# A change to a kernel

A Trainium2 kernel in raw Bass. Each change is traced through the code before it is run; then its result is given, and at the end why.

## The inputs

From the reference program:

~~~python
D_MODEL = 1024
BATCH = 1
SEQ = 128
DEPTH = 2
DEC_BATCH = 1
DEC_SEQ = 1024
PAST_LEN = 128
GRID_W = 64
N_MIXERS = 2
N_HYENA = (DEPTH + 1) // 2
N_SSD = DEPTH // 2
RMS_EPS = 1e-6
HY_SHORT_W = 3
HY_EMB = 33
HY_BANDS = (HY_EMB - 1) // 2
HY_HIDDEN = 64
HY_SHORT_DECAY_FRAC = 0.3
HY_LONG_DECAY_FRAC = 1.5
HY_DECAY_TARGET = 1e-2
HY_MAX_DECAY = math.log(HY_DECAY_TARGET) / HY_SHORT_DECAY_FRAC
HY_MIN_DECAY = math.log(HY_DECAY_TARGET) / HY_LONG_DECAY_FRAC
SSD_D_INNER = 2 * D_MODEL
SSD_HEAD_DIM = 64
SSD_HEADS = SSD_D_INNER // SSD_HEAD_DIM
SSD_GROUPS = 4
SSD_STATE = 128
SSD_CONV_W = 5
SSD_CHUNK = 128
SSD_XBC = SSD_D_INNER + 2 * SSD_GROUPS * SSD_STATE
SSD_IN = SSD_D_INNER + SSD_XBC + 2 * SSD_HEADS
N_EXPERTS = 16
EXPERT_FF = 1024
EC_FACTOR = 2
kernel_name = 'hybrid_hyena_ssd_expert_choice_dit_step'
~~~

The reference program's inputs, by name, type and shape:

~~~text
x_prompt: float32 [1, 128, 1024]
x_sample: float32 [1, 1024, 1024]
state_ssd: float32 [1, 1, 2, 32, 64, 128]
c: float32 [1, 1024]
c_ctx: float32 [1024]
norm_g: float32 [2, 2, 1024]
ada_w: float32 [2, 1024, 6144]
ada_b: float32 [2, 6144]
hy_in_w: float32 [1, 1024, 3072]
hy_in_b: float32 [1, 3072]
hy_short_w: float32 [1, 3, 3072]
hy_short_b: float32 [1, 3072]
hy_f_w1: float32 [1, 33, 64]
hy_f_b1: float32 [1, 64]
hy_f_w2: float32 [1, 64, 64]
hy_f_b2: float32 [1, 64]
hy_f_w3: float32 [1, 64, 2048]
hy_f_freq: float32 [1, 64]
hy_f_bias: float32 [1, 1024]
hy_out_w: float32 [1, 1024, 1024]
ssd_in_w: float32 [1, 1024, 5184]
ssd_conv_w: float32 [1, 5, 3072]
ssd_conv_b: float32 [1, 3072]
ssd_dt_bias: float32 [1, 2, 32]
ssd_A_log: float32 [1, 2, 32]
ssd_D: float32 [1, 32]
ssd_norm_g: float32 [1, 2048]
ssd_out_w: float32 [1, 2048, 1024]
moe_router: float32 [2, 1024, 16]
moe_w_gate: float32 [2, 16, 1024, 1024]
moe_w_up: float32 [2, 16, 1024, 1024]
moe_w_down: float32 [2, 16, 1024, 1024]
final_norm_g: float32 [1024]
~~~

## The kernel

This version passes the check below. Parts that the changes do not touch are left out, as marked.

~~~python
from contextlib import ExitStack
import numpy as np
import concourse.bass as bass
from concourse import mybir
F32 = mybir.dt.float32
F32R = mybir.dt.float32r
U32 = mybir.dt.uint32
ALU = mybir.AluOpType
ACT = mybir.ActivationFunctionType
AX = mybir.AxisListType
P = 128
D = 1024
KD = D // P
TILES = 9
# ... lines 15 to 23 left out
HEADS = 32
HEAD = 64
INNER = 2 * D
GROUPS = 4
XBC_TILES = 24
# ... lines 29 to 47 left out
    def __init__(self, eng, sem, base=0):
        self.eng, self.sem, self.base, self.n = eng, sem, base, 0
# ... lines 50 to 55 left out
class Mem:
# ... lines 57 to 62 left out
    def sb(self, name, shape, dt=F32):
        return self.ctx.enter_context(self.nc.sbuf_tensor(self.prefix + name, shape, dt))
    def psum(self, name="banks"):
        return self.ctx.enter_context(self.nc.psum_tensor(self.prefix + name, [P, 8, HALF], F32))
    def sem(self, name):
        sem = self.nc.alloc_semaphore(name=self.prefix + name)
        self.sems.append(sem)
        return sem
# ... lines 71 to 108 left out
def phase_front(nc, io, keep):
    mod = keep["modulation"]
    rows = mod.rows
    with ExitStack() as ctx:
        m = Mem(nc, ctx, "front_")
        RING = 3
# ... lines 115 to 170 left out
        with nc.Block() as block:
# ... lines 172 to 202 left out
            def _(act):
# ... lines 204 to 216 left out
                def tile_evict(t):
# ... lines 218 to 222 left out
                    for k in range(0, ACT_K):
                        gain, shift = args(t, k)
                        act.activation(hf[:, t % HF, k, :], turned_x(k),
                                       ACT.Identity, bias=shift, scale=gain).then_inc(s_ea, 1)
                def tile_lead(t):
# ... lines 228 to 231 left out
                    act.activation(h_hi[:, :, t * P:(t + 1) * P], hf[:, t % HF, :, :], ACT.Copy).then_inc(s_hi, 1)
# ... lines 233 to 243 left out
                for t in range(TILES + 2):
# ... lines 245 to 250 left out
                    if t in WEIGHTS_BEHIND:
                        q = t - WEIGHTS_BEHIND[0]
                        act.wait_ge(keep["s_hy_w"][q], 16)
                        act.activation(split[:, q, 0, :, :], w[:, q, :, :], ACT.Copy).then_inc(s_wh, 1)
# ... lines 255 to 295 left out
            def _(dve):
# ... lines 297 to 326 left out
                def tile_rest(t):
                    dve.wait_ge(s_hi, t + 1)
                    dve.tensor_tensor(h_lo[:, :, t * P:(t + 1) * P], hf[:, t % HF, :, :],
                                      h_hi[:, :, t * P:(t + 1) * P].bitcast(F32), ALU.subtract).then_inc(s_lo, 1)
# ... lines 331 to 349 left out
                for t in range(TILES + 3):
# ... lines 351 to 358 left out
                    if t - 1 in WEIGHTS_BEHIND:
                        q = t - 1 - WEIGHTS_BEHIND[0]
                        dve.wait_ge(s_wh, q + 1)
                        dve.tensor_tensor(split[:, q, 1, :, :], w[:, q, :, :], split[:, q, 0, :, :].bitcast(F32),
                                          ALU.subtract).then_inc(s_wl, 1)
# ... lines 364 to 372 left out
def phase_norm(nc, io, keep, layer):
    x_rows = io["x_dram"].rearrange("(t p) d -> t p d", p=P)
    with ExitStack() as ctx:
        m = Mem(nc, ctx, f"norm{layer}_")
        RING = 4
# ... lines 378 to 405 left out
        with nc.Block() as block:
# ... lines 407 to 416 left out
            def _(act):
# ... lines 418 to 428 left out
                def tile_evict(t):
# ... lines 430 to 432 left out
                    for k in range(0, 4):
                        gain, shift = args(t, k)
                        act.activation(hf[:, t % HF, k, :], pb[:, 6 + k // 4, (k % 4) * P:(k % 4 + 1) * P],
                                       ACT.Identity, bias=shift, scale=gain).then_inc(s_ea, 1)
                def tile_lead(t):
                    act.wait_ge(s_ea, 4 * t + 4)
                    act.wait_ge(s_ed, 4 * t + 4)
                    act.activation(h_hi[:, :, t * P:(t + 1) * P], hf[:, t % HF, :, :], ACT.Copy).then_inc(s_hi, 1)
# ... lines 441 to 443 left out
                for t in range(TILES + 2):
# ... lines 445 to 450 left out
                    if t == DT_SPLIT_AT:
                        act.wait_ge(keep["s_ssd_wdt"], 48)
                        act.activation(dt_split[:, 0, :, :], wdt[:, :, :], ACT.Copy).then_inc(s_dts, 1)
                    if t == SPLIT_AT:
                        act.wait_ge(keep["s_ssd_w"][0], 16)
                        act.activation(split[:, 0, 0, :, :], w[:, 0, :, :], ACT.Copy).then_inc(s_wh, 1)
# ... lines 457 to 481 left out
            def _(dve):
# ... lines 483 to 498 left out
                def tile_rest(t):
                    dve.wait_ge(s_hi, t + 1)
                    dve.tensor_tensor(h_lo[:, :, t * P:(t + 1) * P], hf[:, t % HF, :, :],
                                      h_hi[:, :, t * P:(t + 1) * P].bitcast(F32), ALU.subtract).then_inc(s_lo, 1)
                for t in range(TILES + 3):
# ... lines 504 to 513 left out
                    if t == SPLIT_AT + 1:
                        dve.wait_ge(s_wh, 1)
                        dve.tensor_tensor(split[:, 0, 1, :, :], w[:, 0, :, :], split[:, 0, 0, :, :].bitcast(F32),
                                          ALU.subtract).then_inc(s_wl, 1)
# ... lines 518 to 522 left out
def phase_hyena_in(nc, io, keep):
    mod = keep["modulation"]
    rows = mod.rows
    with ExitStack() as ctx:
# ... lines 527 to 572 left out
        with nc.Block() as block:
# ... lines 574 to 639 left out
            def _(act):
                def evict(q):
# ... lines 642 to 650 left out
                    bias = prm[:, 2, 72 + part * 8 + blk:73 + part * 8 + blk]
                    act.activation(pad[:, pd, 1:1 + CTX_ROWS], pb[:, bank(q), 0:CTX_ROWS], ACT.Identity, bias=bias)
                    act.activation(pad[:, pd, LAT_AT + 1:THIRD + 3], pb[:, bank(q), CTX_ROWS:THIRD], ACT.Identity, bias=bias)
                    act.activation(pad[:, pd, THIRD + 3:GAPPED + 1].rearrange("p (a c) -> p a c", c=THIRD),
                                   pb[:, bank(q) + 1:bank(q) + 3, 0:THIRD], ACT.Identity, bias=bias).then_inc(s_ev, 1)
                    act.wait_ge(s_ev, q + 1)
                    act.activation(mid[:, pd, :], pad[:, pd, 1:1 + GAPPED], ACT.Identity,
                                   bias=prm[:, 2, 96 + part * 8 + blk:97 + part * 8 + blk],
                                   scale=prm[:, 2, 24 + part * 8 + blk:25 + part * 8 + blk]).then_inc(s_mid, 1)
                def lead(q):
# ... lines 661 to 664 left out
                    act.activation(split[:, q % 2, 0, :, :], w[:, q % 3, :, :], ACT.Copy).then_inc(s_hi, 1)
                def evict_u(blk, gos):
                    b = blk % 2
                    for go in gos:
# ... lines 669 to 672 left out
                        act.activation(u_rows[:, b, tiles[0]:tiles[1], :],
                                       pb[:, 6 + go % 2, 0:(tiles[1] - tiles[0]) * P].rearrange("p (a c) -> p a c", c=P),
                                       ACT.Copy).then_inc(s_ur, 1)
# ... lines 676 to 688 left out
            def _(dve):
                def rest(q):
                    dve.wait_ge(s_hi, q + 1)
                    dve.tensor_tensor(split[:, q % 2, 1, :, :], w[:, q % 3, :, :],
                                      split[:, q % 2, 0, :, :].bitcast(F32), ALU.subtract).then_inc(s_lo, 1)
# ... lines 694 to 758 left out
class Filter:
    PIECES = 3
    WIDTH = FOLD // PIECES
    def __init__(self, nc, m, io, filt, prm, columns, later, mod):
        self.io, self.filt, self.col = io, filt, columns
        self.bias, self.freq = [prm[:, 3, F_ROW + n:F_ROW + n + 1] for n in range(2)], prm[:, 3, F_ROW + 2:F_ROW + 3]
        with ExitStack() as until_lead:
            self.z, arg, turns = [until_lead.enter_context(nc.sbuf_tensor("filter_" + name, shape, F32)) for name, shape in
# ... lines 767 to 806 left out
    def first_angle(self, dve, pb, layer):
        ch = Chain(dve, self.s_dve)
        arg, col = self.arg[layer], self.col
# ... lines 810 to 815 left out
        dve.tensor_scalar(arg[:, :].rearrange("p (a c) -> p a c", c=self.WIDTH), pb[:, 0:self.PIECES, 0:self.WIDTH],
                          self.freq, col[:, layer:1 + layer], ALU.mult, ALU.add).then_inc(self.s_first, 1)
# ... lines 818 to 859 left out
def phase_long_conv(nc, io, keep):
    with ExitStack() as ctx:
        m = Mem(nc, ctx, "conv_")
        with ExitStack() as rounded:
            rates, win_r, ut_r, taps_r, z_r, kf_ctx_r = [
                rounded.enter_context(nc.sbuf_tensor("conv_rounded_" + name, shape, F32R)) for name, shape in CONV_TILES]
# ... lines 866 to 915 left out
        with nc.Block() as block:
# ... lines 917 to 1033 left out
            def _(act):
                act.wait_ge(s_negt, 16)
                with act.Fori(0, 2) as h:
                    act.wait_ge(s_half, h * 64 + 64)
                    for n in range(TAP_TILES):
# ... lines 1039 to 1041 left out
                        act.activation(win[:, n % 2, :], delta, ACT.Exp, scale=negt[:, tt:tt + 1]).then_inc(s_win, 1)
                        if n == 5:
                            act.activation(kf_ctx_r[:, :, :], taps[:, 16:18, :], ACT.Copy).then_inc(s_zh, 1)
                    def lead_filter(n):
                        act.wait_ge(s_zk, h * 8 + (n + 1))
                        act.activation(kf_r[:, n, :, :], z[:, n, :, :], ACT.Copy).then_inc(s_zh, 1)
                    def keep_filter(at):
                        act.wait_ge(s_kd, h * BLOCKS + (at + (2 if ORDER[at] in (2, 4, 6) else 1)))
                        act.activation(kf(ORDER[at]), pb[:, 2 * (at % 3):2 * (at % 3) + 2, :], ACT.Copy).then_inc(s_ke, 1)
                    def lead_input(i):
                        n = INPUT_SUMS[i]
                        act.wait_ge(s_zu, h * 8 + (i + 1))
                        act.activation(lead_in[n], ut[:, 7:9, :] if n == 3 else z[:, n, :, :], ACT.Copy).then_inc(s_zh, 1)
# ... lines 1055 to 1069 left out
                    act.activation(win_r[:, 0, :], ut[:, 0, :], ACT.Copy).then_inc(s_zh, 1)
# ... lines 1071 to 1078 left out
                    for ct in range(CT_HALF):
# ... lines 1080 to 1085 left out
                        act.activation(v[:, 3 * HALF:4 * HALF], pb[:, 6, :], ACT.Copy).then_inc(s_ve, 1)
            @block.vector
            def _(dve):
                tt_ = dve.tensor_tensor
                with dve.Fori(0, 2) as h:
# ... lines 1091 to 1101 left out
                    def rest(out, src, lead, ready):
                        dve.wait_ge(s_zh, h * 18 + ready)
                        tt_(out, src, lead.bitcast(F32), ALU.subtract).then_inc(s_zl, 1)
# ... lines 1105 to 1128 left out
                    tt_(zz(1), a, b, ALU.subtract).then_inc(s_zk, 1)
                    rest_filter(0)
                    rest_filter(1)
                    tt_(zz(2), zz(4), zz(6), ALU.subtract).then_inc(s_zk, 1)
                    tt_(zz(3), zz(7), zz(5), ALU.subtract).then_inc(s_zk, 1)
# ... lines 1134 to 1144 left out
                    stt(zz(5), q(4), -SQ, q(2), ALU.mult, ALU.subtract).then_inc(s_zk, 1)
# ... lines 1146 to 1162 left out
                    tt_(zz(2), x(0), x(2), ALU.subtract).then_inc(s_zu, 1)
                    tt_(x(3), x(3), x(1), ALU.subtract).then_inc(s_zu, 1)
                    tt_(zz(0), a, b, ALU.add).then_inc(s_zu, 1)
                    tt_(zz(1), a, b, ALU.subtract).then_inc(s_zu, 1)
# ... lines 1167 to 1171 left out
                    stt(zz(5), b, -SQ, x(2), ALU.mult, ALU.subtract).then_inc(s_zu, 1)
# ... lines 1173 to 1236 left out
            def _(pool):
                for h in range(2):
                    if h:
                        pool.wait_ge(s_iv, h * CT_HALF)
                    for a, b in zip(FWD_PIECES, FWD_PIECES[1:]):
                        pool.dma_start(rates[:, a:b], io["fwd"][:, a:b]).then_inc(s_fwd, 16)
class Router:
    COLS = 32
    BATCHES = ((0, 5), (5, TILES))
    def __init__(self, m, io, keep, layer, pb, turn_bank, part_bank, small_bank):
# ... lines 1247 to 1279 left out
        self.s_ex = m.sem("exp_ready")
# ... lines 1281 to 1307 left out
    def keep_turned(self, act, t):
# ... lines 1309 to 1311 left out
        act.activation(self.ht[:, :, :].rearrange("p (a k) c -> p a (k c)", a=2), self.turned, ACT.Copy).then_inc(self.s_ht, 1)
    def keep_parts(self, act, t):
# ... lines 1314 to 1316 left out
        act.activation(self.parts[:, :], self.part, ACT.Copy).then_inc(self.s_pk, 1)
    def exps(self, act, n):
        a, b = self.BATCHES[n]
        act.wait_ge(self.s_sh, n + 1)
        act.activation(self.ex[:, a:b, :], self.lg[:, a:b, :], ACT.Exp).then_inc(self.s_ex, 1)
# ... lines 1322 to 1379 left out
    def shift(self, dve, ch, n):
# ... lines 1381 to 1383 left out
        dve.tensor_tensor(self.lg[:, a:b, :], self.lg[:, a:b, :], self.top[:, 0, a:b].unsqueeze(2).broadcast_to([P, b - a, EXPERTS]),
                          ALU.subtract).then_inc(self.s_sh, 1)
    def soft(self, dve, ch, n):
        a, b = self.BATCHES[n]
        dve.wait_ge(self.s_ex, n + 1)
# ... lines 1389 to 1396 left out
def phase_hyena_out(nc, io, keep):
    x_rows = io["x_dram"].rearrange("(t p) d -> t p d", p=P)
    with ExitStack() as ctx:
# ... lines 1400 to 1431 left out
        with nc.Block() as block:
# ... lines 1433 to 1464 left out
            def _(act):
                def lead(t):
# ... lines 1467 to 1470 left out
                    act.activation(g_parts[:, t % 2, 0, :, :], g[:, t % G_RING, :, :], ACT.Copy).then_inc(s_hi, 1)
                for half in range(2):
                    act.wait_ge(s_w[half], 16)
                    for piece in range(W_PIECES):
                        ks, cols = weight_piece(half, piece)
                        act.activation(w_parts[:, 0, ks, cols], w[:, ks, cols], ACT.Copy).then_inc(s_hi, 1)
# ... lines 1477 to 1533 left out
            def _(dve):
# ... lines 1535 to 1541 left out
                def rest(t):
                    dve.wait_ge(s_hi, lead_count(t))
                    dve.tensor_tensor(g_parts[:, t % 2, 1, :, :], g[:, t % G_RING, :, :],
                                      g_parts[:, t % 2, 0, :, :].bitcast(F32), ALU.subtract).then_inc(s_lo, 1)
# ... lines 1546 to 1670 left out
def phase_route(nc, io, keep, layer):
    x_rows = io["x_dram"].rearrange("(t p) d -> t p d", p=P)
    h_rows = io["h_dram"].rearrange("(t p) d -> t p d", p=P)
    with ExitStack() as ctx:
# ... lines 1675 to 1712 left out
        s_ex = m.sem("exp_ready")
# ... lines 1714 to 1716 left out
        with nc.Block() as block:
# ... lines 1718 to 1746 left out
            def _(act):
# ... lines 1748 to 1755 left out
                def turned(t):
# ... lines 1757 to 1759 left out
                    act.activation(ht[:, t % 2, :, :].rearrange("p (a k) c -> p a (k c)", a=2),
                                   pb[:, 2 * (t % 2):2 * (t % 2) + 2, :], ACT.Copy).then_inc(s_ht, 1)
                def keep_parts(t):
# ... lines 1763 to 1765 left out
                    act.activation(parts[:, t % 2, :], pb[:, PART_BANK + t % 2, 0:P], ACT.Copy).then_inc(s_pe, 1)
                def exps(n):
                    a, b = BATCHES[n]
                    act.wait_ge(s_sh, n + 1)
                    act.activation(ex[:, a:b, :], lg[:, a:b, :], ACT.Exp).then_inc(s_ex, 1)
# ... lines 1771 to 1832 left out
            def _(dve):
# ... lines 1834 to 1853 left out
                def shift(n):
# ... lines 1855 to 1857 left out
                    dve.tensor_tensor(lg[:, a:b, :], lg[:, a:b, :], top[:, 0, a:b].unsqueeze(2).broadcast_to([P, b - a, EXPERTS]),
                                      ALU.subtract).then_inc(s_sh, 1)
                def soft(n):
                    a, b = BATCHES[n]
                    dve.wait_ge(s_ex, n + 1)
# ... lines 1863 to 1889 left out
def phase_experts(nc, io, keep, layer):
    with ExitStack() as ctx:
# ... lines 1892 to 1924 left out
        with nc.Block() as block:
# ... lines 1926 to 1965 left out
            def _(pe):
# ... lines 1967 to 1975 left out
                with pe.Fori(0, EXPERTS) as e:
                    pe.wait_ge(s_xt, e * 3 + 3)
                    for f in range(KD):
                        half, col = f // 4, (f % 4) * P
# ... lines 1980 to 2011 left out
            def _(act):
                def keep_rows(e1):
# ... lines 2014 to 2016 left out
                    act.activation(xt[:, 4:8, 0:CAP_LAT], pb[:, 5, :].rearrange("p (a c) -> p a c", c=P), ACT.Copy
                                   ).then_inc(s_xt, 1)
                    act.activation(xt[:, :, CAP_LAT:SLOTS], pb[:, 6, 0:P].rearrange("p (a c) -> p a c", c=CAP_CTX), ACT.Copy
                                   ).then_inc(s_xt, 1)
                def lead(e, half, part):
# ... lines 2022 to 2024 left out
                    act.activation(wd[:, half, 0, ks, :], ring[:, 4 + half, ks, :], ACT.Copy).then_inc(s_wh, 1)
                def hidden(e, f):
                    act.wait_ge(s_hid, e * 16 + (2 * f + 1))
                    act.activation(hid_parts[:, 0, f, :], hid[:, f % 2, :], ACT.Copy).then_inc(s_hh, 1)
# ... lines 2029 to 2042 left out
            def _(dve):
                def rest(e, half, part):
                    dve.wait_ge(s_wh, e * 4 + (2 * half + part + 1))
                    ks = slice(4 * part, 4 * part + 4)
                    dve.tensor_tensor(wd[:, half, 1, ks, :], ring[:, 4 + half, ks, :], wd[:, half, 0, ks, :].bitcast(F32),
                                      ALU.subtract).then_inc(s_wl, 1)
# ... lines 2049 to 2051 left out
                with dve.Fori(0, EXPERTS) as e:
                    for f in range(KD):
# ... lines 2054 to 2060 left out
                        dve.tensor_tensor(hid_parts[:, 1, f, :], hid[:, f % 2, :], hid_parts[:, 0, f, :].bitcast(F32),
                                          ALU.subtract).then_inc(s_hl, 1)
# ... lines 2063 to 2088 left out
R_DT, R_DA, R_CUM, R_W, R_TOT = range(5)
# ... lines 2090 to 2100 left out
def xbc_tile_of(q):
# ... lines 2102 to 2104 left out
    if g == GROUPS:
        return Z_TILES + 2 * GROUPS - 1
# ... lines 2107 to 2110 left out
    if g == GROUPS - 1 and j >= 6:
        return Z_TILES + GROUPS + j - 6
# ... lines 2113 to 2132 left out
GW = INNER // GROUPS
GH = HEADS // GROUPS
def per_head(ap):
    return ap.unsqueeze(2).broadcast_to([P, ap.shape[-1], HEAD])
def by_head(ap):
    return ap.rearrange("p (h c) -> p h c", c=HEAD)
FWD, BWD = 0, 1
U_TURN, U_LAST, U_DECAY, U_ROWS, U_GROUP, GROUP_UNITS = 0, 2, 3, 9, 12, 33
U_B, U_X, U_INIT, U_STEP = 0, (3, 7, 11, 14), (6, 10), 17
def phase_ssd_in(nc, io, keep):
    with ExitStack() as ctx:
# ... lines 2144 to 2150 left out
        eend = m.sb("decay_end", [P, TILES, 2 * HEADS])
# ... lines 2152 to 2175 left out
        s_side = [m.sem(f"side_bank_emptied{b}") for b in range(2)]
# ... lines 2177 to 2182 left out
        prm, rates, tri, ident = keep["prm"], keep["rates"], keep["tri"], keep["ident"]
# ... lines 2184 to 2187 left out
        def S(n):
            return work[0:2 * HEADS, n * TOK:(n + 1) * TOK]
        def bank(q):
            return 3 * (q % 2)
        def side(u):
            return pb[:, 6 + u % 2, :]
        def wait_empty(eng, u):
            if u >= 2:
                eng.wait_ge(s_side[u % 2], u // 2)
        def wait_taken(eng, u):
            eng.wait_ge(s_side[u % 2], u // 2 + 1)
# ... lines 2199 to 2202 left out
        def chunk_of(s, d):
            if s == CTX_SLOT:
                return 0
            return 1 + s if d == FWD else 8 - s
# ... lines 2207 to 2210 left out
        def wait_out_free(act, q):
            if q >= 2:
                act.wait_ge(s_st[q % 2], STORED_BEFORE[q])
            if q >= 2 + LEAD_IN:
                g, j = place(q - 2)
                if j == 0 and g < GROUPS:
# ... lines 2217 to 2219 left out
        with nc.Block() as block:
            @block.sync
            def _(sp):
# ... lines 2223 to 2230 left out
                def keep_init(g, d):
                    wait_taken(sp, unit(g, U_INIT[d]))
                    sp.dma_start(io["s_dram"][1 if d == FWD else 8, :, g, d, :], state[:, d, 0, :]).then_inc(s_kept[d][0], 16)
# ... lines 2234 to 2237 left out
                def keep_step(g, i):
                    for d in range(2):
                        wait_taken(sp, step_unit(g, i, d))
                        sp.dma_start(io["s_dram"][2 + i if d == FWD else 7 - i, :, g, d, :], state[:, d, (i + 1) % 2, :]
# ... lines 2242 to 2255 left out
                for q in range(TILES_IN):
                    if q >= LEAD_IN:
# ... lines 2258 to 2260 left out
                        if j == 5 and g + 1 < GROUPS:
# ... lines 2262 to 2271 left out
                for d in range(2):
                    for b in range(2):
                        sp.wait_ge(s_kept[d][b], 64 * GROUPS)
                sp.wait_ge(s_xs, 16 * GROUPS)
                sp.wait_ge(s_out, 64 * GROUPS)
            @block.tensor
            def _(pe):
# ... lines 2279 to 2288 left out
                def turn_rates(which):
                    for t in range(LAST_TILE):
                        ins = pe.transpose(side(U_TURN + which)[:, t * 64:(t + 1) * 64], S(which)[:, t * P:(t + 1) * P],
                                           ident[0:64, 0:64])
                    ins.then_inc(s_unit, 1)
                def turn_last():
                    wait_empty(pe, U_LAST)
                    for which in range(2):
                        ins = pe.transpose(side(U_LAST)[:, which * 64:(which + 1) * 64], S(which)[:, LAST_TILE * P:TOK],
                                           ident[0:64, 0:64])
                    ins.then_inc(s_unit, 1)
                def cumulate(n):
                    left, back = ((TRI_LE, 0), (TRI_GE, 1), (TRI_GT, 0), (TRI_LT, 1), (None, 0), (None, 1))[n]
                    wait_empty(pe, U_DECAY + n)
                    pe.matmul(side(U_DECAY + n)[:, 0:TILES * HEADS], ones[:, :] if left is None else tri[:, left, :],
                              rates[:, :, R_DA, back * HEADS:(back + 1) * HEADS], start=True, stop=True).then_inc(s_unit, 1)
                def cumulate_rows(n):
                    wait_empty(pe, U_ROWS + n)
                    for t in range(*ROW_PARTS[n]):
                        for back, right in ((0, TRI_LE), (1, TRI_GE)):
                            ins = pe.matmul(pb[back * HEADS:(back + 1) * HEADS, 6 + (U_ROWS + n) % 2, (t % 4) * P:(t % 4 + 1) * P],
                                            rates[:, t, R_DA, back * HEADS:(back + 1) * HEADS], tri[:, right, :],
                                            start=True, stop=True)
                    ins.then_inc(s_unit, 1)
                def turn(q, u, part):
                    pe.wait_ge(s_si, XBC_BEFORE[q] + 1)
                    wait_empty(pe, u)
                    for n, c in enumerate(range(*PARTS[part])):
                        ins = pe.transpose(side(u)[:, n * P:(n + 1) * P], out[:, q % 2, columns(c)], ident)
                    ins.then_inc(s_unit, 1)
                def turn_init(g, d):
# ... lines 2320 to 2322 left out
                    for j in range(4):
                        ins = pe.transpose(side(u)[:, j * P:(j + 1) * P], init[:, d, j, :], ident)
                    ins.then_inc(s_unit, 1)
                def contribute(g, s):
# ... lines 2327 to 2329 left out
                    for d in range(2):
# ... lines 2331 to 2334 left out
                        if s == CTX_SLOT:
                            for j in range(4):
                                ins = pe.matmul(side(u)[:, j * P:(j + 1) * P], xw[:, d, j * P:(j + 1) * P], b_rows,
                                                start=True, stop=True)
                        else:
                            ins = pe.matmul(side(u), b_rows, xw[:, d, :], start=True, stop=True)
# ... lines 2341 to 2390 left out
                product3(pe, lambda piece: pb[0:2 * HEADS, 3 + piece, 0:THIRD], (dt_split[:, 0, :, :], dt_split[:, 1, :, :]),
# ... lines 2392 to 2400 left out
            def _(act):
                ch = Chain(act, s_act)
                def lead(q):
# ... lines 2404 to 2409 left out
                    act.activation(split[:, q % 2, 0, :, :], w[:, q % SSD_RING, :, :], ACT.Copy).then_inc(s_hi, 1)
# ... lines 2411 to 2415 left out
                def xbc_tile(q):
# ... lines 2417 to 2421 left out
                    act.activation(pad[:, b, 2:2 + CTX_ROWS], pb[:, bank(q), 0:CTX_ROWS], ACT.Copy)
                    act.activation(pad[:, b, LAT_AT + 2:THIRD + 4], pb[:, bank(q), CTX_ROWS:THIRD], ACT.Copy)
                    act.activation(pad[:, b, THIRD + 4:GAPPED + 2].rearrange("p (a c) -> p a c", c=THIRD),
                                   pb[:, bank(q) + 1:bank(q) + 3, 0:THIRD], ACT.Copy).then_inc(s_ev, 1)
# ... lines 2426 to 2428 left out
                    act.activation(mid[:, b, :], pad[:, b, 2:2 + GAPPED], ACT.Identity,
                                   bias=prm[:, 1, x:x + 1], scale=prm[:, 0, 2 * XBC_TILES + x:2 * XBC_TILES + x + 1]
# ... lines 2431 to 2433 left out
                    act.wait_ge(s_cv, n + 1)
                    wait_out_free(act, q)
                    act.activation(out[:, q % 2, :], mid[:, n % 2, :], ACT.Silu).then_inc(s_si, 1)
                def decays(n):
                    u = U_DECAY + n
                    slot, back = ((R_CUM, 0), (R_CUM, 1), (None, 0), (None, 1), (R_TOT, 0), (R_TOT, 1))[n]
                    act.wait_ge(s_unit, u + 1)
                    cols = slice(back * HEADS, (back + 1) * HEADS)
                    dst = eend[:, :, cols] if slot is None else rates[:, :, slot, cols]
                    act.activation(dst, side(u)[:, 0:TILES * HEADS].rearrange("p (a c) -> p a c", c=HEADS),
                                   ACT.Copy if slot == R_CUM else ACT.Exp).then_inc(s_side[u % 2], 1)
                def keep_rows(n):
                    u, (t0, t1) = U_ROWS + n, ROW_PARTS[n]
                    act.wait_ge(s_unit, u + 1)
                    act.activation(S(2)[:, t0 * P:t1 * P], side(u)[0:2 * HEADS, 0:(t1 - t0) * P], ACT.Copy).then_inc(s_side[u % 2], 1)
                def b_rows(g, part):
                    u, (c0, c1) = unit(g, U_B + part), PARTS[part]
                    act.wait_ge(s_unit, u + 1)
                    act.activation(brow[:, c0:c1, :].rearrange("p t c -> p (t c)"), side(u)[:, 0:(c1 - c0) * P], ACT.Copy
                                   ).then_inc(s_side[u % 2], 1)
                def x_rows(g, j, part):
# ... lines 2455 to 2462 left out
                    act.activation(xrow[:, c0:c1, j * P:(j + 1) * P], side(u)[:, 0:(c1 - c0) * P].rearrange("p (t c) -> p t c", c=P),
                                   ACT.Copy).then_inc(s_side[u % 2], 1)
                def first_state(g, d):
# ... lines 2466 to 2470 left out
                    act.activation(state[:, d, 0, :], side(u), ACT.Copy).then_inc(s_side[u % 2], 1)
                def ctx_end(g):
                    for d in range(2):
# ... lines 2474 to 2477 left out
                        act.activation(ctx_state[:, d, :, :].rearrange("p a c -> p (a c)"), side(u), ACT.Copy
                                       ).then_inc(s_side[u % 2], 1)
# ... lines 2480 to 2514 left out
                ch.step(act.activation(hcol[:, 2:3], hcol[:, 1:2], ACT.Exp))
                act.wait_ge(s_dt, 1)
                act.activation(S(0).rearrange("p (a c) -> p a c", c=THIRD), pb[0:2 * HEADS, 3:6, 0:THIRD],
                               ACT.Identity, bias=hcol[:, 0:1]).then_inc(s_dv, 1)
                act.wait_ge(s_dv, 1)
                ch.link(act.activation(S(1), S(0), ACT.Abs))
                ch.link(act.activation(S(2), S(1), ACT.Exp, scale=-1.0))
# ... lines 2522 to 2535 left out
            def _(dve):
                ch = Chain(dve, s_dve)
                def rest(q):
# ... lines 2539 to 2541 left out
                    dve.tensor_tensor(split[:, q % 2, 1, :, :], w[:, q % SSD_RING, :, :], split[:, q % 2, 0, :, :].bitcast(F32),
                                      ALU.subtract).then_inc(s_lo, 1)
# ... lines 2544 to 2556 left out
                def keep_rates(which):
                    u = U_TURN + which
                    dve.wait_ge(s_unit, u + 1)
                    dve.tensor_copy(rates[:, 0:LAST_TILE, which, :], side(u).rearrange("p (a c) -> p a c", c=64)
                                    ).then_inc(s_side[u % 2], 1)
                def keep_last():
                    dve.wait_ge(s_unit, U_LAST + 1)
                    for which in range(2):
                        ins = dve.tensor_copy(rates[:, LAST_TILE, which, :], side(U_LAST)[:, which * 64:(which + 1) * 64])
                    ins.then_inc(s_side[U_LAST % 2], 1)
                def row_weights():
                    wait_taken(dve, U_DECAY + 2)
                    wait_taken(dve, U_DECAY + 3)
                    dve.tensor_tensor(rates[:, :, R_W, :], rates[:, :, R_DT, :], eend[:, :, :], ALU.mult).then_inc(s_rw, 1)
                def weigh(g, s, d):
# ... lines 2572 to 2578 left out
                    h0 = d * HEADS + g * GH
                    dve.tensor_tensor(by_head(xw[:, d, :]), by_head(xrow[:, c, :]), per_head(rates[:, c, R_W, h0:h0 + GH]), ALU.mult
                                      ).then_inc(s_xw, 1)
                def decay(g, i, d):
# ... lines 2583 to 2590 left out
                    h0 = d * HEADS + g * GH
                    dve.tensor_tensor(by_head(state[:, d, nxt, :]), by_head(state[:, d, now, :]),
                                      per_head(rates[:, c, R_TOT, h0:h0 + GH]), ALU.mult).then_inc(s_dec, 1)
                def add(g, i, d):
# ... lines 2595 to 2597 left out
                    dve.tensor_tensor(state[:, d, nxt, :], state[:, d, nxt, :], side(u), ALU.add).then_inc(s_side[u % 2], 1)
                def slot(g, s):
# ... lines 2600 to 2606 left out
                def middle(q):
# ... lines 2608 to 2614 left out
                    if j >= 6:
                        slot(g, 2 * (j - 6))
                    if j == 0:
                        slot(g - 1, 6)
                def end(q):
# ... lines 2620 to 2625 left out
                    if j >= 6:
                        slot(g, 2 * (j - 6) + 1)
# ... lines 2628 to 2676 left out
def phase_scan(nc, io, keep):
    x_rows = io["x_dram"].rearrange("(t p) d -> t p d", p=P)
    N = TILES * GROUPS
    RING = 3
    with ExitStack() as ctx:
        m = Mem(nc, ctx, "scan_")
        w = m.sb("w", [P, Z_TILES, D])
        cum = m.sb("cum", [P, RING, 2, GH, P])
        ec = m.sb("ec", [P, 2, 2 * GH, P])
# ... lines 2686 to 2690 left out
        cbm = m.sb("cbm", [P, 2, 2, P])
        yc = m.sb("yc", [P, RING, 4, P])
        sq = m.sb("sq", [P, GROUPS, GW])
# ... lines 2694 to 2701 left out
        s_w = [m.sem(f"w_in{g}") for g in range(GROUPS)]
        s_gate = m.sem("gate_in")
        s_cum = [m.sem(f"cum_in{b}") for b in range(RING)]
        s_in = [m.sem(f"group_in{b}") for b in range(RING)]
        s_x = [m.sem(f"x_in{b}") for b in range(2)]
        s_st = keep["s_scan_x_stored"]
        s_one = m.sem("ones_ready")
        s_gw = m.sem("w_scaled")
# ... lines 2710 to 2717 stand in the diff
        s_mix = m.sem("mix_ready")
        s_y = m.sem("y_done")
        s_yk = m.sem("y_kept")
        s_zg = m.sem("gated")
        s_sq = m.sem("squared")
        s_pj = m.sem("projected")
# ... lines 2724 to 2730 left out
        rates, ident, tri, prm = keep["rates"], keep["ident"], keep["tri"], keep["prm"]
# ... lines 2732 to 2737 left out
        def group_in(n):
            return sum(48 if k < GROUPS else 64 for k in range(n % RING, n + 1, RING))
        with nc.Block() as block:
            @block.sync
            def _(sp):
                def load(n):
                    t, g, r = n // GROUPS, n % GROUPS, n % RING
                    if n >= RING:
                        sp.wait_ge(s_zg, n - RING + 1)
                    src = bass.AP(io["row_dram"].tensor, (t * 2 * HEADS + g * GH) * P, [[0, P], [HEADS * P, 2], [1, GH * P]])
                    sp.dma_start(cum[:, r, :, :, :].rearrange("p d h l -> p d (h l)"), src).then_inc(s_cum[r], 16)
# ... lines 2749 to 2761 left out
                for n in range(N):
                    load(n)
                    if n < GROUPS:
# ... lines 2765 to 2777 left out
            def _(pe):
# ... lines 2779 to 2784 left out
                def project(n):
                    t, g = n // GROUPS, n % GROUPS
# ... lines 2787 to 2797 left out
                def y(n):
                    t, r, b = n // GROUPS, n % RING, n % 2
                    pe.wait_ge(s_mix, n + 1)
                    if t:
                        pe.wait_ge(s_ce, n - GROUPS + 1)
                    if n >= 2:
                        pe.wait_ge(s_yk, 4 * (n - 1))
                    kinds = [(xdt[:, b, d, :], cum[:, r, d, :, :]) for d in range(2)]
                    if t:
                        kinds = [(sg[:, r, d, :], ec[:, b, d * GH:(d + 1) * GH, :]) for d in range(2)] + kinds
# ... lines 2808 to 2832 left out
            def _(act):
                def start_decays(n):
                    r, b = n % RING, n % 2
                    act.wait_ge(s_cum[r], 16 * (n // RING + 1))
                    act.wait_ge(s_y, n - 1)
                    act.activation(ec[:, b, :, :], cum[:, r, :, :, :].rearrange("p d h l -> p (d h) l"), ACT.Exp).then_inc(s_e, 1)
                def decays(n):
                    t, g, r = n // GROUPS, n % GROUPS, n % RING
# ... lines 2841 to 2855 stand in the diff
                    if t:
                        act.wait_ge(s_red, t)
                    act.activation(sq[:, g, :], yc[:, n % RING, :, :].rearrange("p a l -> p (a l)"), ACT.Square).then_inc(s_sq, 1)
                def root(t):
                    act.wait_ge(s_ss, t + 1)
                    if t:
                        act.wait_ge(s_rcp, t)
                    act.activation(st[:, 0:1], pb[:, STATS_BANK, 0:1], ACT.Sqrt, bias=keep["eps"][:, 0:1], scale=1.0 / INNER
                                   ).then_inc(s_rt, 1)
                for n in range(N + 3):
                    if n < N:
                        decays(n)
                    if GROUPS <= n + 1 < N:
                        start_decays(n + 1)
                    if 1 <= n <= N:
                        square(n - 1)
                    if n >= 6 and n % 4 == 2:
# ... lines 2873 to 2888 stand in the diff
                    if n >= 2:
                        dve.wait_ge(s_y, n - 1)
                    x4 = by_head(xg[:, r, :]).unsqueeze(1).broadcast_to([P, 2, GH, HEAD])
                    dt4 = rates[:, t, R_DT, :].rearrange("p (d h) -> p d h", d=2)[:, :, g * GH:(g + 1) * GH].unsqueeze(3
# ... lines 2893 to 2898 stand in the diff
                    dve.tensor_tensor(cbm[:, b, :, :], pb[:, CB_BANK, 0:P].unsqueeze(1).broadcast_to([P, 2, P]),
                                      tri[:, TRI_LE:TRI_GE + 1:2, :], ALU.mult).then_inc(s_cbm, 1)
                def gating(n):
                    t, g, r = n // GROUPS, n % GROUPS, n % RING
                    dve.wait_ge(s_y, n + 1)
                    if n >= RING:
                        dve.wait_ge(s_pj, n - RING + 1)
                        dve.wait_ge(s_sq, n - RING + 1)
                    for j in range(4):
                        k = 4 * g + j
                        dve.scalar_tensor_tensor(yc[:, r, j, :], xbc[:, r, j, :], keep["d_skip"][:, k:k + 1],
                                                 pb[:, y_bank(n), j * P:(j + 1) * P], ALU.mult, ALU.add).then_inc(s_yk, 1)
                    dve.wait_ge(s_yk, 4 * n + 4)
# ... lines 2912 to 2918 stand in the diff
                def scale_w(g):
                    dve.wait_ge(s_w[g], 16)
                    for k in range(4 * g, 4 * g + 4):
                        dve.tensor_scalar(w[:, k, :], w[:, k, :], prm[:, 1, XBC_TILES + k:XBC_TILES + k + 1], None, ALU.mult
                                          ).then_inc(s_gw, 1)
                def residual(t):
                    dve.wait_ge(s_rt, t + 1)
                    dve.reciprocal(st[:, 1:2], st[:, 0:1]).then_inc(s_rcp, 1)
                    dve.wait_ge(s_rcp, t + 1)
                    dve.wait_ge(s_pj, 4 * t + 4)
# ... lines 2929 to 2942 left out
                    dve.tensor_tensor(part[:, 0, :], part[:, 0, :], part[:, 1, :], ALU.add).then_inc(s_add, 1)
                    dve.wait_ge(s_add, 3 * t + 2)
                    dve.tensor_tensor(part[:, 1, 0:2 * P], part[:, 0, 0:2 * P], part[:, 0, 2 * P:4 * P], ALU.add).then_inc(s_add, 1)
                    dve.wait_ge(s_add, 3 * t + 3)
                    if t:
                        dve.wait_ge(s_ss, t)
                    dve.tensor_tensor(red[:, :], part[:, 1, 0:P], part[:, 1, P:2 * P], ALU.add).then_inc(s_red, 1)
# ... lines 2950 to 2956 stand in the diff
                    if n < N:
                        mix(n)
                    if n < GROUPS:
                        scale_w(n)
                    if n >= 5 and n % 4 == 1:
                        sum_squares(n // 4 - 1)
                    if n >= 7 and n % 4 == 3:
                        residual(n // 4 - 1)
def phase_final(nc, io, keep):
    x_rows = io["x_dram"].rearrange("(t p) d -> t p d", p=P)
    with ExitStack() as ctx:
# ... lines 2968 to 2979 left out
        with nc.Block() as block:
            @block.sync
            def _(sp):
# ... lines 2983 to 2986 left out
                for t in range(TILES):
                    sp.wait_ge(s_y, t + 1)
                    dst = io["y_prompt"][0] if t == 0 else io["y_sample"][0, (t - 1) * P:t * P, :]
                    sp.dma_start(dst, x[:, t, :]).then_inc(s_out, 16)
                sp.wait_ge(s_out, 16 * TILES)
            @block.scalar
            def _(act):
                for t in range(TILES):
# ... lines 2995 to 2997 left out
                    act.activation(st[:, t, 1:2], st[:, t, 0:1], ACT.Sqrt, bias=keep["eps"][:, 0:1], scale=1.0 / D
# ... lines 2999 to 3008 left out
def build(nc, io):
    with ExitStack() as ctx:
        m = Mem(nc, ctx)
        tri = m.sb("tri", [P, 5, P])
        keep = {
# ... lines 3014 to 3021 left out
            "s_const": ctx.enter_context(nc.semaphore("const_in")),
# ... lines 3023 to 3039 left out
        with nc.sbuf_tensor("hyena_rounded_work", [P, KD * D], F32R) as rounded:
# ... lines 3041 to 3076 left out
        with ExitStack() as ssd:
            keep["rates"] = ssd.enter_context(nc.sbuf_tensor("rates", [P, TILES, 5, 2 * HEADS], F32))
            with ExitStack() as inner:
# ... lines 3080 to 3083 left out
                keep["ssd_wdt"] = early.sb("wdt", [P, KD, 2 * HEADS])
                keep["ssd_hcol"] = early.sb("head_columns", [2 * HEADS, 3])
# ... lines 3086 to 3088 left out
                keep["ssd_dt_split"] = early.sb("wdt_split", [P, 2, KD, 2 * HEADS], F32R)
# ... lines 3090 to 3153 left out
OUTPUTS = {"y_prompt": (1, CTX_ROWS, D), "y_sample": (1, LAT, D), "new_state": (1, 1, 2, HEADS, HEAD, 128)}
SCRATCH = {"vec_dram": (2, 2, 4, D), "x_dram": (TOK, D), "h_dram": (TOK, D),
           "x0_dram": (KD, P, GAPPED), "u_dram": (P, TILES, D), "g_dram": (KD, P, TOK),
           "xbc_dram": (TILES, P, GROUPS, 6, P), "z_dram": (TILES, P, Z_TILES, P), "xrow_dram": (TILES, P, INNER), "s_dram": (TILES, P, GROUPS, 2, INNER // GROUPS),
           "row_dram": (TILES, 2 * HEADS, P)}
# ... lines 3159 to 3173 left out
~~~

## The check

Each version is built for the chip and then run in the instruction-level simulator with its race detector on. The run must end, and the outputs must be finite and agree with the reference within bounds. A version can fail by a data race, a semaphore race, a deadlock, NaN or inf, wrong values, a read of memory that it has not written, or a refusal by the build. The simulator fills memory that was never written with NaN and refuses most reads of bytes that still belong to an earlier tile.

## Change 1, to the kernel above

~~~diff
--- before.py
+++ after.py
@@ -2710,8 +2710,7 @@
         s_cb = m.sem("cb_done")
         s_cbm = m.sem("cb_masked")
         s_e = m.sem("start_decay_ready")
-        s_bx = m.sem("backward_exponents")
-        s_fx = m.sem("forward_exponents")
+        s_fx = m.sem("exponents_ready")
         s_ex = m.sem("decays_ready")
         s_xdt = m.sem("x_weighted")
         s_ce = m.sem("c_decayed")
@@ -2841,15 +2840,14 @@
                     act.wait_ge(s_cum[r], 16 * (n // RING + 1))
                     if t:
                         act.wait_ge(s_e, n - GROUPS + 1)
-                    for h in range(GH):
-                        col = g * GH + h
-                        ins = act.activation(cum[:, r, FWD, h, :], cum[:, r, FWD, h, :], ACT.Relu,
-                                             bias=rates[:, t, R_CUM, col:col + 1], scale=-1.0)
+                    for d in range(2):
+                        for h in range(GH):
+                            col = d * HEADS + g * GH + h
+                            ins = act.activation(cum[:, r, d, h, :], cum[:, r, d, h, :], ACT.Relu,
+                                                 bias=rates[:, t, R_CUM, col:col + 1], scale=-1.0)
                     ins.then_inc(s_fx, 1)
                     act.wait_ge(s_fx, n + 1)
-                    act.activation(cum[:, r, FWD, :, :], cum[:, r, FWD, :, :], ACT.Exp, scale=-1.0).then_inc(s_ex, 1)
-                    act.wait_ge(s_bx, n + 1)
-                    act.activation(cum[:, r, BWD, :, :], cum[:, r, BWD, :, :], ACT.Exp).then_inc(s_ex, 1)
+                    act.activation(cum[:, r, :, :, :], cum[:, r, :, :, :], ACT.Exp, scale=-1.0).then_inc(s_ex, 1)
                 def square(n):
                     t, g = n // GROUPS, n % GROUPS
                     act.wait_ge(s_zg, n + 1)
@@ -2873,16 +2871,6 @@
                         root(n // 4 - 1)
             @block.vector
             def _(dve):
-                def exponents(n):
-                    t, g, r = n // GROUPS, n % GROUPS, n % RING
-                    dve.wait_ge(s_cum[r], 16 * (n // RING + 1))
-                    if t:
-                        dve.wait_ge(s_e, n - GROUPS + 1)
-                    for h in range(GH):
-                        col = HEADS + g * GH + h
-                        ins = dve.tensor_scalar(cum[:, r, BWD, h, :], cum[:, r, BWD, h, :], rates[:, t, R_CUM, col:col + 1], 0.0,
-                                                ALU.subtract, ALU.min)
-                    ins.then_inc(s_bx, 1)
                 def prepare(n):
                     t, g, r, b = n // GROUPS, n % GROUPS, n % RING, n % 2
                     dve.wait_ge(s_in[r], group_in(n))
@@ -2893,6 +2881,7 @@
                                                                                       ).broadcast_to([P, 2, GH, HEAD])
                     dve.tensor_tensor(xdt[:, b, :, :].rearrange("p d (h c) -> p d h c", c=HEAD), x4, dt4, ALU.mult).then_inc(s_xdt, 1)
                     if t:
+                        dve.wait_ge(s_e, n - GROUPS + 1)
                         dve.tensor_tensor(ec[:, b, :, :], ec[:, b, :, :], xbc[:, r, CT:CT + 1, :].broadcast_to([P, 2 * GH, P]),
                                           ALU.mult).then_inc(s_ce, 1)
                     dve.wait_ge(s_cb, n + 1)
@@ -2912,7 +2901,7 @@
                     dve.tensor_tensor(yc[:, r, :, :], yc[:, r, :, :], zg[:, r, :, :], ALU.mult).then_inc(s_zg, 1)
                 def mix(n):
                     r, b = n % RING, n % 2
-                    dve.wait_ge(s_ex, 2 * n + 2)
+                    dve.wait_ge(s_ex, n + 1)
                     dve.wait_ge(s_cbm, n + 1)
                     dve.tensor_tensor(cum[:, r, :, :, :], cum[:, r, :, :, :], cbm[:, b, :, :].unsqueeze(2).broadcast_to([P, 2, GH, P]),
                                       ALU.mult).then_inc(s_mix, 1)
@@ -2950,7 +2939,6 @@
                 dve.memset(ones[:, :], 1.0).then_inc(s_one, 1)
                 for n in range(N + 4):
                     if n < N:
-                        exponents(n)
                         prepare(n)
                     if 1 <= n <= N:
                         gating(n - 1)
~~~

### Trace

1. Hunks in diff order.
 - Semaphores: `s_bx` goes, and `s_fx` is renamed "exponents_ready".
 - ACT `decays(n)`: the Relu loop now covers d = 0 and 1 (16 instructions instead of 8), and one Exp covers `cum[:, r, :, :, :]` instead of two Exps. `s_ex` rises by 1 per n instead of 2. The `s_bx` wait goes.
 - DVE `exponents(n)` is deleted, with its waits on `s_cum[r]` and `s_e` and its increment of `s_bx`.
 - DVE `prepare(n)` gains `dve.wait_ge(s_e, n - GROUPS + 1)` before the `ec` multiply.
 - DVE `mix(n)` waits `s_ex >= n + 1` instead of `2 * n + 2`.
 - The DVE loop drops its call of `exponents(n)`.

2. Values. Does the backward half still compute the same thing? The old DVE form was `(x - rate) min 0` followed by `Exp`. The new form is Relu(-x + rate), then Exp with scale -1, which is exp(-max(rate - x, 0)) = exp(min(x - rate, 0)). The two are equal, and the forward half already used this form. Bias column: with d=1, `d * HEADS + g * GH + h` is 32 + 8g + h, the old `HEADS + g * GH + h`. With d=0 it is 8g + h, as before. For n=35, t=8, g=3, h=7 and d=1 the column is 63, the last of 64. FWD, BWD = 0, 1, so d indexes `cum` correctly.

3. Operands. `rates[:, t, R_CUM, col:col + 1]` is a [P,1] pointer bias in SBUF, and the scale is an immediate; the Trainium skill's ScalarE page gives both as operands of an ACTIVATE. The BWD R_CUM columns are written in `phase_ssd_in` by `decays(n)` with n=1 (slot R_CUM, back=1), in an earlier block; the old DVE code read the same bytes. The large Exp spans 2 x 8 x 128 = 2048 contiguous fp32 per partition, three free dims, the same view that `mix` already takes on DVE. In and out are the same bytes element for element, so there is no partial overlap. No buffer grows.

4. Relu before Exp. Is one increment on the 16th Relu enough? `ins` after both loops is the d=1, h=7 activation, and it raises `s_fx` once per n. `act.wait_ge(s_fx, n + 1)` is met at 1 for n=0, 18 for n=17 and 36 for n=35. The ScalarE queue is described in the skill's PSUM page as strict FIFO, while increments fire on completion of the instruction carrying them, so the last one stands for the 15 earlier results as long as they finish in queue order. All 16 run on one pipelined engine with equal length. The Exp starts only after that wait, so the count closes the step.

5. `s_ex` count. The single Exp gives 1 per n: 1, 18 and 36 after n=0, 17 and 35. `mix` waits for 1, 18 and 36. Reaching n+1 means the whole of both directions is done. The only printed waiter on `s_ex` is `mix`; a waiter in left-out lines cannot be checked. The same holds for `s_bx`, whose only printed waiter was in `decays`, now removed; its setter went too.

6. The load of `cum`. DVE no longer waits on `s_cum[r]`. Does DVE touch `cum` without an order after the DMA? `prepare` reads `xg`, `rates`, `ec`, `xbc`, `pb` and `tri`, not `cum`. `mix(n)` does read it, after `s_ex >= n + 1`; that Exp follows ACT's own `act.wait_ge(s_cum[r], 16 * (n // RING + 1))`. The chain DMA → ACT → DVE is complete. Reload: `load(n)` waits `s_zg >= n - 2`, that is gating(n-3), which follows `s_y >= n - 2`, so y(n-3) has read slot r. ACT's accesses for n-3 precede mix(n-3) through `s_ex`, and mix precedes y through `s_mix`.

7. `ec` and `s_e`. The old `exponents(n)` wait also covered the read of `ec` by `prepare`. The added line covers it now. start_decays first runs with n+1=4 in ACT trip 3 and raises `s_e` to 1; prepare(4) waits for 1. At n=20 it waits for 17, which start_decays(20) gives; at n=35 it waits for 32, the last increment. For n<4 neither side uses `ec`.
 Would ACT overwrite `ec[b]` too early now that it waits less for DVE? start_decays(n) waits `s_y >= n - 1`, so y(n-2), the last reader of that half, is done. y(n-2) itself waited `s_ce >= n - 5`, the DVE multiply at n-2. For n=6: `s_y >= 5` means y(4), which needed `s_ce >= 1`, prepare(4). Closed.
 In-place Relu against the raw read by start_decays: ACT's `act.wait_ge(s_e, n - GROUPS + 1)` still stands in `decays`. The former second writer, DVE, is gone.

8. ACT running ahead. ACT trip n is decays(n), start_decays(n+1), square(n-1) and, for `n >= 6 and n % 4 == 2`, root(n // 4 - 1). Without `s_bx`, decays(n) can start before DVE trip n. It touches only `cum` slot n%3 and `rates`; slot n%3 belongs to n alone until load(n+3). square(n-1) waits `s_zg >= n`, so ACT reaches trip n+1 only after gating(n-1). `yc`, `sq` and `st` keep their own waits: `s_zg`, `s_red`, `s_ss`, `s_rcp`. No new PSUM access is added, so the bank pairs do not change.

9. Deadlock. DVE trip n: prepare(n) waits `s_e >= n - 3`, from start_decays(n) in ACT trip n-1. That waits for y(n-2), needing mix(n-2), in DVE trip n-2. Trip 4: start_decays(4) in ACT trip 3 waits `s_y >= 3`, y(2); mix(2) needs decays(2) only. DVE passes it. mix(n) needs decays(n), which follows square(n-2), needing gating(n-2) in DVE trip n-1. Every arrow points to an earlier trip or an earlier place, and one old dependency (ACT on DVE through `s_bx`) is gone, so no cycle is created. Moving the `s_e` wait after the `s_xdt` increment lets that increment come earlier, which cannot block anyone. At the tail, trips past 35 call neither decays nor mix.

10. DVE neighbours. With `exponents` removed, prepare(n) follows the end of trip n-1, whose last writer may be mix, `scale_w`, `sum_squares` or `residual`. The `xdt` write into half b is guarded by `s_y >= n - 1`. The `cbm[b]` write in prepare(n) comes after mix(n-2) read it; y(n-2) followed mix(n-2), and `s_y >= n - 1` waited for it. Nothing relied on the deleted instructions as spacing.

11. Weighing. The formula is algebraically the same, the counts match at first, middle and last trips, and the removed waits are replaced by chains. The riskiest access is the DVE multiply on `ec`, closed by the added `dve.wait_ge(s_e, n - GROUPS + 1)`; next is the `cum` read in `mix`, closed by `dve.wait_ge(s_ex, n + 1)`. What remains is only unseen users of `s_ex` or `s_bx`. The forecast is a pass.

Verdict before the run: it passes the check (chance of passing: 95 in 100).

### Result

The version passed the check. It also gave the right result on a Trainium2 chip.

## Why change 1 passed

A near version produced NaN or inf:

~~~text
NonfiniteError: dt.float32@scan_cum_set+1152:[[6144, 128], [1, 128]]_acted has 3426 nonfinite elements, 20.91064453125%
~~~

From that version to this one (the hunks that bear on the fault; 2 others are left out):

~~~diff
--- before.py
+++ after.py
@@ -2441,9 +2441,6 @@
                     cols = slice(back * HEADS, (back + 1) * HEADS)
                     dst = eend[:, :, cols] if slot is None else rates[:, :, slot, cols]
-                    sums = side(u)[:, 0:TILES * HEADS].rearrange("p (a c) -> p a c", c=HEADS)
-                    if slot == R_CUM:
-                        act.activation(dst, sums, ACT.Identity, scale=-1.0).then_inc(s_side[u % 2], 1)
-                    else:
-                        act.activation(dst, sums, ACT.Exp).then_inc(s_side[u % 2], 1)
+                    act.activation(dst, side(u)[:, 0:TILES * HEADS].rearrange("p (a c) -> p a c", c=HEADS),
+                                   ACT.Copy if slot == R_CUM else ACT.Exp).then_inc(s_side[u % 2], 1)
                 def keep_rows(n):
                     u, (t0, t1) = U_ROWS + n, ROW_PARTS[n]
@@ -2846,7 +2844,9 @@
                         for h in range(GH):
                             col = d * HEADS + g * GH + h
-                            ins = act.activation(cum[:, r, d, h, :], cum[:, r, d, h, :], ACT.Exp,
-                                                 bias=rates[:, t, R_CUM, col:col + 1])
-                    ins.then_inc(s_ex, 1)
+                            ins = act.activation(cum[:, r, d, h, :], cum[:, r, d, h, :], ACT.Relu,
+                                                 bias=rates[:, t, R_CUM, col:col + 1], scale=-1.0)
+                    ins.then_inc(s_fx, 1)
+                    act.wait_ge(s_fx, n + 1)
+                    act.activation(cum[:, r, :, :, :], cum[:, r, :, :, :], ACT.Exp, scale=-1.0).then_inc(s_ex, 1)
                 def square(n):
                     t, g = n // GROUPS, n % GROUPS
@@ -2903,8 +2904,6 @@
                     dve.wait_ge(s_ex, n + 1)
                     dve.wait_ge(s_cbm, n + 1)
-                    for d in range(2):
-                        ins = dve.scalar_tensor_tensor(cum[:, r, d, :, :], cum[:, r, d, :, :], 1.0,
-                                                       cbm[:, b, d, :].unsqueeze(1).broadcast_to([P, GH, P]), ALU.min, ALU.mult)
-                    ins.then_inc(s_mix, 1)
+                    dve.tensor_tensor(cum[:, r, :, :, :], cum[:, r, :, :, :], cbm[:, b, :, :].unsqueeze(2).broadcast_to([P, 2, GH, P]),
+                                      ALU.mult).then_inc(s_mix, 1)
                 def scale_w(g):
                     dve.wait_ge(s_w[g], 16)
~~~

The riskiest place is the range of the exponent. One Exp covers both halves of `cum[:, r, :, :, :]`, including pairs on the masked side where row sum minus `rates` can be large and positive. The line that keeps it finite is the `ACT.Relu` with `bias=rates[:, t, R_CUM, col:col + 1], scale=-1.0`. It leaves max(rate - x, 0), and `ACT.Exp, scale=-1.0` of that is at most 1. `mix` then multiplies finite values by the mask.

The near version negated the sums in `rates` and ran `ACT.Exp` straight on x - rate. Its clamp, `ALU.min` with 1.0, came only afterwards, in `mix`. The message names the activated values of `scan_cum`. A row of 6144 is 3 x 2 x 8 x 128, so offset 1152 = 1024 + 128, counted in elements, is slot 0, backward half, head 1. The 3426 of 128 x 128 = 16384 elements are 20.91%. Overflow to inf is the likely kind; the message says only nonfinite.

The deciding rule is that a version fails by NaN or inf, and the message shows it applied to an intermediate result of an activation: a later minimum comes too late. Whether that later minimum would have rescued the near version on a chip is not run.

The trace in hindsight. Step 2 decided it: the identity exp(min(x - rate, 0)) also bounds every result by 1, though the trace used it for equality and never named overflow as the risk. Step 4 closes the order of the in-place Relu and Exp.

Step 9 has a false phrase: "mix(2) needs decays(2) only". `mix` also has `dve.wait_ge(s_cbm, n + 1)`, so mix(2) needs `s_cbm` at 3, from prepare(2), which itself waits for `s_cb` at 3 from the tensor engine. The increments of `s_cb` stand in left-out lines, so the claim that no cycle exists rested partly on lines not shown. The pass settles that doubt for the simulator, and the right chip result shows that run ended. It also settles step 5's doubt about unseen users of `s_bx` and `s_ex`.

To carry over. When exponentials of differences are moved or merged, check that each exponent is clamped before the Exp itself, since this check rejects a nonfinite intermediate even if a later minimum or mask would remove it.
